# A change to a kernel

A Trainium2 kernel in raw Bass. Each change is traced through the code before it is run; then its result is given, and at the end why.

## The inputs

From the reference program:

~~~python
D_MODEL = 1024
BATCH = 1
SEQ = 1024
DEPTH = 1
CHUNK = 64
D_MIX = D_MODEL
ATT_HEADS = 8
ATT_KV_HEADS = 2
ATT_GROUP = ATT_HEADS // ATT_KV_HEADS
ATT_HEAD_DIM = 64
WINDOW = 128
WINDOW_CHUNKS = WINDOW // CHUNK
ATT_WIDTH = ATT_HEADS * ATT_HEAD_DIM
ATT_KV_WIDTH = ATT_KV_HEADS * ATT_HEAD_DIM
M_HEADS = 4
M_QK_DIM = 64
M_V_DIM = 128
M_QK_WIDTH = M_HEADS * M_QK_DIM
M_WIDTH = M_HEADS * M_V_DIM
CONV_K = 4
D_FF = ((8 * D_MODEL + 3 * 256 - 1) // (3 * 256)) * 256
SPLIT_SIZES = (ATT_WIDTH, ATT_KV_WIDTH, ATT_KV_WIDTH,
               M_QK_WIDTH, M_QK_WIDTH, M_WIDTH, M_WIDTH, M_HEADS, M_HEADS)
D_IN_PROJ = sum(SPLIT_SIZES)
EPS = 1e-6
kernel_name = "hymba_swa_sink_mlstm_swiglu"
_drawn_inputs = setup_inputs
def setup_inputs(seed: int = 0) -> dict:
    key = jax.random.key(seed)
    ks = jax.random.split(key, 20)
    n = jax.random.normal
    f32 = jnp.float32
    x = n(ks[0], (BATCH, SEQ, D_MODEL), f32)
    g_mix = 1.0 + 0.02 * n(ks[1], (DEPTH, D_MODEL), f32)
    w_in = n(ks[2], (DEPTH, D_MODEL, D_IN_PROJ), f32) * D_MODEL ** -0.5
    b_i = 0.1 * n(ks[3], (DEPTH, M_HEADS), f32)
    b_f = jnp.linspace(3.0, 6.0, M_HEADS, dtype=f32)[None, :] + 0.1 * n(ks[4], (DEPTH, M_HEADS), f32)
    b_gates = jnp.concatenate([b_i, b_f], axis=-1)
    conv_qk = n(ks[5], (DEPTH, CONV_K, 2 * M_QK_WIDTH), f32) * CONV_K ** -0.5
    q_norm_gain = 1.0 + 0.02 * n(ks[6], (DEPTH, ATT_HEAD_DIM), f32)
    k_norm_gain = 1.0 + 0.02 * n(ks[7], (DEPTH, ATT_HEAD_DIM), f32)
    attn_sinks = n(ks[8], (DEPTH, ATT_HEADS), f32)
    g_attn_out = 1.0 + 0.02 * n(ks[9], (DEPTH, ATT_WIDTH), f32)
    g_mlstm_out = 1.0 + 0.02 * n(ks[10], (DEPTH, M_WIDTH), f32)
    w_out = n(ks[11], (DEPTH, D_MIX, D_MODEL), f32) * D_MIX ** -0.5
    g_ffn = 1.0 + 0.02 * n(ks[12], (DEPTH, D_MODEL), f32)
    w_gate = n(ks[13], (DEPTH, D_MODEL, D_FF), f32) * D_MODEL ** -0.5
    w_up = n(ks[14], (DEPTH, D_MODEL, D_FF), f32) * D_MODEL ** -0.5
    w_down = n(ks[15], (DEPTH, D_FF, D_MODEL), f32) * D_FF ** -0.5
    return {"x": x, "g_mix": g_mix, "w_in": w_in, "b_gates": b_gates, "conv_qk": conv_qk,
            "q_norm_gain": q_norm_gain, "k_norm_gain": k_norm_gain, "attn_sinks": attn_sinks,
            "g_attn_out": g_attn_out, "g_mlstm_out": g_mlstm_out, "w_out": w_out,
            "g_ffn": g_ffn, "w_gate": w_gate, "w_up": w_up, "w_down": w_down}
def setup_inputs(seed=0):
    import zlib
    import numpy as np
    out = dict(_drawn_inputs(seed))
    spreads = {}
    factors = {'q_norm_gain': 5.648,
     'k_norm_gain': 6.176,
     'g_attn_out': 5.147,
     'g_mlstm_out': 5.089,
     'g_ffn': 5.124}
    for name, (base, spread) in spreads.items():
        noise = np.random.default_rng([zlib.crc32(name.encode()), seed]).standard_normal(out[name].shape)
        drawn = base * np.exp(spread * noise) if base else spread * noise
        out[name] = __import__('jax').numpy.asarray(drawn.astype(out[name].dtype))
    for name, factor in factors.items():
        out[name] = (out[name] * factor).astype(out[name].dtype)
    return out
~~~

## The kernel

This version passes the check below. Parts that the changes do not touch are left out, as marked.

~~~python
from contextlib import ExitStack
import numpy as np
import concourse.bass as bass
from concourse import mybir
ALU = mybir.AluOpType
ACT = mybir.ActivationFunctionType
AX = mybir.AxisListType
F32 = mybir.dt.float32
F32R = mybir.dt.float32r
P = 128
CHUNK = 64
HEADS = 8
KV = 2
HD = 64
MH = 4
DK = 64
DV = 128
TAPS = 4
EPS = 1e-6
NEG = -1.0e30
C_TRI, C_BIAS, C_FIRST, C_END = 0, 128, 640, 1152
G_CONV, G_OUT, G_K, G_Q, G_ROWS = 0, 16, 24, 25, 26
G_MIX, G_EPS, G_COLS = 26, 34, 35
# ... lines 24 to 38 left out
def hymba_block(nc, x, g_mix, w_in, b_gates, conv_qk, q_gain, k_gain, sinks,
                g_att, g_ml, w_out, g_ffn, w_gate, w_up, w_down, consts, x_cols, out):
    S, D = x.shape[1], x.shape[2]
    DFF = w_gate.shape[2]
    T = S // P
    K = D // P
    N = 512
    F = DFF // P
    H = S // 2
    JS = F // 2
    AQ, AK = 0, HEADS * HD
    MQ = AK + 2 * KV * HD
    MV = MQ + 2 * MH * DK
    MO = MV + MH * DV
    GATES = MO + MH * DV
    NKV = 2 * MH + 2 * KV * HD
    RING, RAW = 16, 2
    GROUPS = 7
    UNITS = 5 * T
    ALL = GROUPS * T
    BY_ACT = 2 * K
# ... lines 60 to 71 left out
    with ctx:
        base = [(nc.sbuf_base + 31) // 32 * 32]
        def place(name, shape, dt=F32, at=None):
            size = 4 * int(np.prod(shape[1:]))
            start = base[0] if at is None else at
            assert start + size <= nc.sbuf_usable_end, (name, start + size - nc.sbuf_usable_end)
            t = nc.alloc_sbuf_tensor_at(name, list(shape), dt, offset=start)
            end = (start + size + 31) // 32 * 32
            if at is None:
                base[0] = end
            return t, end
        def sem(name):
            return ctx.enter_context(nc.semaphore(name))
# ... lines 85 to 127 left out
        J = base[0]
# ... lines 129 to 142 left out
        qi, e = place("qi", [P, 2, P], at=e)
        cst, e = place("cst", [P, 2, DV + 1], at=e)
        msq, e = place("msq", [P, MH * DV], at=e)
        sig0, _ = place("sig0", [P, N], at=J)
# ... lines 147 to 149 left out
        G = j_end
# ... lines 151 to 154 left out
        V = g_end
# ... lines 156 to 163 left out
        Z = e
        E = v_end
# ... lines 166 to 174 left out
        qkT, e = place("qkT", [P, 4, S], at=E)
        mvx, e = place("mvx", [P, T, MH, DV + 1], at=e)
        bias, e = place("bias", [P, 2, N], at=E)
        qT0, e = place("qT0", [P, 4, P], at=e)
# ... lines 179 to 187 left out
        SIDE = 4 * 4 * H
# ... lines 189 to 196 left out
        SLOT = 2 * 4 * N
        UPPER = [Z + 4 * SIDE, Z + 4 * SIDE + SLOT, V]
        LOWER = [W1 + 2 * SIDE + SLOT * i for i in range(4)] + [R0, M1 + SIDE, M1 + SIDE + SLOT]
# ... lines 200 to 202 left out
        LAST_LOW = M1 + SLOT
# ... lines 204 to 222 left out
        banks = [ctx.enter_context(nc.psum_tensor(f"banks{i}", [P, 2, N], F32)) for i in range(4)]
        bank = [banks[i // 2][:, i % 2, :] for i in range(8)]
# ... lines 225 to 251 left out
        dve_step = sem("dve_step")
# ... lines 253 to 287 left out
        it_exp = sem("it_exp")
        d_masked = sem("d_masked")
        kw_ready = sem("kw_ready")
        scd_ready = sem("scd_ready")
        sig_ready = sem("sig_ready")
        num_done = sem("num_done")
        cup_done = sem("cup_done")
        c_ready = sem("c_ready")
        mh_ready = sem("mh_ready")
        ssb_done = sem("ssb_done")
        pq_ready = sem("query_squares")
# ... lines 299 to 360 left out
        def slice_source(n):
            g, k = 1 + n // K, n % K
            if g == 1:
                return [((0, 8), w_in_k[k, :, GATES:GATES + 8]),
                        ((8, NKV), w_in_k[k, :, AK:AK + 2 * KV * HD])]
            if g < 5:
                c = {2: MV, 3: MO, 4: AQ}[g]
                return [((0, N), w_in_k[k, :, c:c + N])]
            return [((0, N), w_out_k[k, :, (g - 5) * N:(g - 4) * N])]
        NS = 6 * K
        def raw_count(n):
            return sum(16 * len(slice_source(m)) for m in range(K + n % RAW, n + 1, RAW))
        SILU_AT = (T + 4, T + 6, 2 * T, 2 * T + 1)
        PARAMS = 10
        EARLY_HIGH = ([(0, 1), (0, 2)], [(0, 6), (0, 5)], [(0, 7), (0, 3)], [(0, 4)], [], [(1, 1), (1, 2)], [], [])
        FORMS = (1, 2, 6, 5, 7, 3, 4)
        A_HI = (1, 2, 4, 6, 5, 7, 3)
        QUADS = [("gate", 0), ("up", 0)]
# ... lines 379 to 381 left out
        NQ = len(QUADS)
        GU = {kq: n for n, kq in enumerate(x for x in QUADS if x[0] != "down")}
        def at_form(f):
            return FORMS.index(f)
        SLOTS = [{1: 0, 2: 1, 7: 3, 3: 4, 5: 5, 6: 6, 4: 7},
# ... lines 387 to 396 left out
        QA, QB = NQ - 2, NQ - 1
        LAST_SUMS = [(QA, 5), (QA, 6), (QA, 4), (QB, 5), (QB, 6), (QB, 4), (QA, 7), (QB, 7)]
        LAST_HIGH = [(QA, 1), (QA, 2), (QA, 6), (QA, 5), (QB, 1), (QB, 2), (QA, 4), (QB, 6), (QB, 5), (QB, 4),
                     (QA, 7), (QA, 3), (QB, 7), (QB, 3)]
        LAST_LOWS = [(QA, 1), (QA, 2), (QB, 1), (QB, 2), (QA, 6), (QB, 6), (QA, 5), (QB, 5),
                     (QA, 7), (QB, 7), (QA, 3), (QB, 3), (QA, 4), (QB, 4)]
        LAST_PRODUCTS = [(QA, 1), (QA, 2), (QB, 1), (QB, 2)] + [(q, f) for f in FORMS[2:] for q in (QA, QB)]
        def sum_count(q, f):
            if q >= QA:
                return 4 * QA + LAST_SUMS.index((q, f)) + 1
            if q == 1:
                return 4 * q + {5: 1, 6: 2, 4: 3, 7: 4}[f]
            return 4 * q + {5: 1, 6: 2, 7: 3, 4: 4}[f]
        def high_count(q, f):
            return 7 * QA + LAST_HIGH.index((q, f)) + 1 if q >= QA else 7 * q + at_form(f) + 1
        def low_count(q, f):
            return 7 * QA + LAST_LOWS.index((q, f)) + 1 if q >= QA else 7 * q + at_form(f) + 1
        def slot(q, f):
            return SLOTS[q][f]
        def last_user(q, f):
            for before in range(q - 1, -1, -1):
                for form in reversed(FORMS):
                    if SLOTS[before][form] == SLOTS[q][f]:
                        return before, form
            return None
        def product(g, f):
            n = at_form(f)
            if g == 0:
                return (1, 3)[n] if n < 2 else n + 3
            if g == 1:
                return (2, 4)[n] if n < 2 else n + 8
            return 7 * g + n + 1
        def copy_of(g, n):
            return ((1, 3, 4), (2, 5, 6))[g][n] if g < 2 else 3 * g + n + 1
        def add_of(g, n):
            return ((1, 3, 4), (2, 5, 6))[g][n] if g < 2 else 3 * g + n + 1
        def slot_free(engine, q, f):
            if q == QB:
                engine.wait_ge(gu_done, product(GU["up", JS - 1], 5 if f in (5, 6, 4) else 6))
            user = last_user(q, f)
            if user is None:
                return
            kind, j = QUADS[user[0]]
            if kind == "down":
                engine.wait_ge(dn_done, 14 * j + 2 * at_form(user[1]) + 2)
            else:
                engine.wait_ge(gu_done, product(GU[kind, j], user[1]))
        def block_source(q, r, c):
            kind, j = QUADS[q]
            f = j + c * JS
            if kind == "down":
                f = j + r * JS
                return w_down_r[f * P:(f + 1) * P, c * N:(c + 1) * N]
            w = w_gate_k if kind == "gate" else w_up_k
            return w[:, 4 * r:4 * r + 4, f * P:(f + 1) * P]
        def bcast(ap, n):
            return ap.unsqueeze(len(ap.shape)).to_broadcast(list(ap.shape) + [n])
        nm_dram = nc.dram_tensor("nm_rows", [T, MH * P], F32, kind="Internal").ap()
        rstd_dram = nc.dram_tensor("rstd_rows", [2, H], F32, kind="Internal").ap()
        block = ctx.enter_context(nc.Block())
        @block.sync
        def _(sp):
            def load_x(i):
                sp.dma_start(x_in[i][:, :, :], x_p[:, 2 * i:2 * i + 2, :]).then_inc(x_in_s[i], 16)
            def load_x_second(i):
                sp.dma_start(actT_raw[:, 1, 4 * i:4 * i + 4, :],
                             x_cols_k[:, 4 * i:4 * i + 4, H:S]).then_inc(xc1_s[i], 16)
            for k in range(K):
                sp.dma_start(actT_raw[:, 0, k, :], x_cols_k[:, k, 0:H]).then_inc(xc_s if k == 0 else w0_s[k], 16)
                sp.dma_start(w0_raw[:, k, :], w_in_k[k, :, MQ:MQ + N]).then_inc(w0_s[k], 16)
                if k == 3:
# ... lines 468 to 470 left out
                    for i, g in enumerate((g_att, g_ml)):
                        rows = slice(G_OUT + 4 * i, G_OUT + 4 * i + 4)
                        sp.dma_start(prow[rows, :], g.rearrange("a (k p) -> (a k) p", p=P)).then_inc(par_s, 16)
                    for half in range(2):
                        sp.dma_start(prow[G_K:G_K + 1, half * HD:(half + 1) * HD], k_gain).then_inc(par_s, 16)
# ... lines 476 to 487 left out
            def load_nm(t):
                if t >= 2:
                    sp.wait_ge(it_exp, t - 1)
                    sp.wait_ge(d_sum, t - 1)
                sp.dma_start(nm_b[t % 2][:, :],
                             nm_dram[t:t + 1, :].to_broadcast([P, MH * P])).then_inc(nm_s[t % 2], 16)
            for n in range(K, NS):
# ... lines 495 to 510 left out
                if n == 4 * K + 4:
                    sp.wait_ge(mh_ready, T)
                    sp.wait_ge(num_done, T)
                    for i, c in enumerate((C_FIRST, C_BIAS)):
                        sp.dma_start(bias[:, i, :], consts[:, c:c + N]).then_inc(late_s, 16)
# ... lines 516 to 521 left out
            def block_load(q, r, c, f, done):
                s = slot(q, f)
                if q == 0 and f == 7:
                    sp.wait_ge(wb_done, T)
                if q == 1 and s == AT_ACT:
                    sp.wait_ge(wb_done, T + 4)
                slot_free(sp, q, f)
                src = block_source(q, r, c)
                dst = wr_raw[s][:, :]
                if len(src.shape) == 3:
                    dst = dst.rearrange("p (k n) -> p k n", k=4)
                sp.dma_start(dst, src).then_inc(done, 16)
# ... lines 534 to 542 left out
            def store(t, half, added_):
                sp.wait_ge(down_add, 14 * (JS - 2) + added_)
                sp.dma_start(out_t[t, :, half * N:(half + 1) * N],
                             x1[:, t, half * N:(half + 1) * N]).then_inc(out_s, 16)
# ... lines 547 to 556 left out
        def _(pool):
# ... lines 558 to 575 left out
            def exponents(t):
# ... lines 577 to 579 left out
                else:
                    pool.wait_ge(scd_ready, t)
                for h in range(MH):
                    c = t * MH + h
# ... lines 584 to 590 left out
            def normalise(t):
                pool.wait_ge(p_inv, t + 1)
                nc.gpsimd.tensor_tensor(prob[t % 2][:, 0:4, :], prob[t % 2][:, 0:4, :], bcast(dsum[:, 0:4], P),
                                        ALU.mult).then_inc(p_ready[0], 1)
            def add_squares(t):
                pool.wait_ge(sqa_done, t + 1)
                nc.gpsimd.tensor_tensor(sqb[:, 0:2 * P], sqb[:, 0:2 * P], sqb[:, 2 * P:4 * P],
                                        ALU.add).then_inc(sqa_half, 1)
                pool.wait_ge(sqa_half, t + 1)
                nc.gpsimd.tensor_tensor(sqb[:, 0:P], sqb[:, 0:P], sqb[:, P:2 * P],
                                        ALU.add).then_inc(sqa_added, 1)
# ... lines 602 to 607 left out
            for n in range(NS):
                g = 1 + n // K
                if g >= 3 and n % K == 0:
                    pool.wait_ge(unit_done, (g - 2) * T)
                if n == 4 * K:
# ... lines 613 to 620 left out
            def block_sum(q, f, a, b):
                if q == 1 and slot(q, f) == LAST_UPPER:
                    pool.wait_ge(h2_tp, 2 * (T - 1))
                slot_free(pool, q, f)
                nc.gpsimd.tensor_tensor(wr_raw[slot(q, f)][:, :], wr_raw[slot(q, a)][:, :],
                                        wr_raw[slot(q, b)][:, :], ALU.subtract).then_inc(wsum, 1)
            def block_low(q, f):
                pool.wait_ge(wf_hi, high_count(q, f))
                s = slot(q, f)
                nc.gpsimd.tensor_tensor(wr_lo[s][:, :], wr_raw[s][:, :], wr_hi[s][:, :].bitcast(F32),
                                        ALU.subtract).then_inc(wf_lo, 1)
# ... lines 632 to 687 left out
            for f in (7, 3, 4):
                block_low(QA, f)
                block_low(QB, f)
        @block.tensor
        def _(pe):
            def three(ps, x_hi, x_lo, wh, wl, first, last, more=False):
                nc.tensor.matmul(ps, x_hi, wh, start=first, stop=False, skip_group_check=more)
                nc.tensor.matmul(ps, x_hi, wl, start=False, stop=False, skip_group_check=more)
                return nc.tensor.matmul(ps, x_lo, wh, start=False, stop=last, skip_group_check=more)
            def transpose_tile(t):
                for b in range(2):
                    if t >= 1:
                        pe.wait_ge(h2_raw, 2 * (t - 1) + b + 1)
                        pe.wait_ge(h2_split, min(2 * (t - 1) + b + 1, T))
                    if b == 0:
                        pe.wait_ge(h2_ready, t + 1)
                    for j in range(4):
                        last = nc.tensor.transpose(bank[2 + b][:, j * P:(j + 1) * P],
                                                   h2buf[t % 2][:, (4 * b + j) * P:(4 * b + j + 1) * P],
                                                   ident[:, :])
                    last.then_inc(h2_tp, 1)
            def unit(U):
# ... lines 710 to 718 left out
                for k in range(K):
                    if k == K // 2 and U >= 4 * T + 4:
                        att_prob_transposes(U - 4 * T - 4)
                    if t == 0:
# ... lines 723 to 728 left out
            def mq_half(b):
                for k in range(K):
                    x_hi, x_lo = actT_hi[:, b, k, :], actT_lo[:, b, k, :]
                    if (b, k) == (0, 6):
                        pe.wait_ge(gains_ready, 1)
                        pe.wait_ge(par_s, 16 * PARAMS)
                        nc.tensor.transpose(bank[7][:, 0:G_ROWS], prow[:, :],
                                            ident[0:G_ROWS, 0:G_ROWS]).then_inc(gains_tp, 1)
                    pe.wait_ge(h_hi, K * b + k + 1)
                    if b == 0:
                        pe.wait_ge(w0_hi, k + 1)
                    for f in range(4):
                        if b == 1 and (k, f) == (0, 3):
                            pe.wait_ge(gains_ready, 2)
                        nc.tensor.matmul(bank[4 * b + f][:, :], w_hi[:, k, f * P:(f + 1) * P], x_hi,
                                         start=k == 0, stop=False)
                    pe.wait_ge(h_split, K * b + k + 1)
                    for f in range(4):
                        nc.tensor.matmul(bank[4 * b + f][:, :], w_hi[:, k, f * P:(f + 1) * P], x_lo,
                                         start=False, stop=False)
                    if b == 0:
                        pe.wait_ge(w0_ready, k + 1)
                    for f in range(4):
                        last = nc.tensor.matmul(bank[4 * b + f][:, :], w_lo[:, k, f * P:(f + 1) * P], x_hi,
                                                start=False, stop=k == K - 1)
                last.then_inc(mq_done, 1)
            def mlstm_scores(t):
                if t >= 1:
                    pe.wait_ge(scd_ready, t)
                a = slice(t * P, (t + 1) * P)
                for h in range(MH):
                    rows = slice((h % 2) * DK, (h % 2 + 1) * DK)
                    last = nc.tensor.matmul(bank[4 + h % 2][:, (h // 2) * P:(h // 2 + 1) * P],
                                            qkT[rows, 2 + h // 2, a], qkT[rows, h // 2, a], start=True, stop=True)
                last.then_inc(sc_done, 1)
            def mlstm_key_transposes(t):
                if t >= 1:
                    pe.wait_ge(kw_ready, t)
                a = slice(t * P, (t + 1) * P)
                for p in range(2):
                    last = nc.tensor.transpose(bank[2][:, p * P:(p + 1) * P], qkT[:, 2 + p, a], ident[:, :])
                last.then_inc(kt_done, 1)
            def value_region(pair):
                return slice(pair * (DV + 1), (pair + 1) * (DV + 1))
            def mlstm_values(t):
                pe.wait_ge(scd_ready, t + 1)
                if t >= 1:
                    pe.wait_ge(mh_ready, t)
                for pair in range(MH // 2):
                    for i in range(2):
                        last = nc.tensor.matmul(bank[6 + i][:, value_region(pair)], scd[:, 2 * pair + i, :],
                                                mvx[:, t, 2 * pair + i, :], start=pair == 0,
                                                stop=t == 0 and pair == 1, skip_group_check=True)
                if t == 0:
                    last.then_inc(num_done, 1)
            def mlstm_states(t):
                pe.wait_ge(c_ready, t + 1)
                for pair in range(MH // 2):
                    for i in range(2):
                        rows = slice(i * DK, (i + 1) * DK)
                        last = nc.tensor.matmul(bank[6 + i][:, value_region(pair)], qi[rows, pair, :],
                                                cst[rows, pair, :], start=False, stop=pair == 1,
                                                skip_group_check=True)
                last.then_inc(num_done, 1)
            def mlstm_updates(t):
                pe.wait_ge(c_ready, t + 1)
                for h in range(MH):
                    rows = slice((h % 2) * DK, (h % 2 + 1) * DK)
                    last = nc.tensor.matmul(bank[3][rows, (h // 2) * (DV + 1):(h // 2 + 1) * (DV + 1)],
                                            kw[:, h, :], mvx[:, t, h, :], start=True, stop=True)
                last.then_inc(cup_done, 1)
            def att_sumsq(t):
                pe.wait_ge(sqa_added, t + 1)
                if t >= 1:
                    pe.wait_ge(ssa_ready, t)
                pe.wait_ge(pTd, min(t + 2, T))
                nc.tensor.matmul(bank[7][:, 0:1], sqb[:, 0:P], ones[:, 0:1], start=True,
                                 stop=True).then_inc(ssa_mm, 1)
            def att_transposes(t):
                pe.wait_ge(qn_ready, t + 1)
                if t >= 4:
                    pe.wait_ge(mixa_ready, t - 3)
                blocks = bank[2][:, :].rearrange("p (b c i n) -> p b c i n", b=2, c=2, i=2)
                for i in range(4):
                    last = nc.tensor.transpose(blocks[:, i // 2, :, i % 2, :],
                                               qn[:, i, :, :].rearrange("p a b -> p (a b)"), ident[:, :])
                last.then_inc(q_tp, 1)
                if t >= 1:
                    pe.wait_ge(mixb_ready, t)
                for kk in range(4):
                    last = nc.tensor.transpose(bank[3][:, kk * P:(kk + 1) * P],
                                               mh[:, t, kk * P:(kk + 1) * P], ident[:, :])
                last.then_inc(mh_tp, 1)
            def att_scores(t):
                pe.wait_ge(qT_ready, t + 1)
                if t >= 1:
                    pe.wait_ge(s_evac, t)
                q = qT[t % 2]
                for c2 in range(2):
                    start = t * P + c2 * CHUNK
                    for b in range(2):
                        o = (c2 * 2 + b) * P
                        for kv, done in ((0, s_kv0), (1, s_kv1)):
                            rows = slice(kv * HD, (kv + 1) * HD)
                            last = nc.tensor.matmul(bank[4 + kv][:, o:o + P], q[rows, 2 * b + c2, :],
                                                    kT[rows, start:start + P], start=True, stop=True)
                            if (c2, b) == (1, 1):
                                last.then_inc(done, 1)
            def att_prob_transposes(t):
                if t >= 2:
                    pe.wait_ge(ssa_ready, t - 1)
                for kv in range(KV):
                    pe.wait_ge(p_ready[kv], t + 1)
                    if t >= 1:
                        pe.wait_ge((pTa, pTd)[kv], t)
                    for j in range(4):
                        last = nc.tensor.transpose(bank[6 + kv][:, j * P:(j + 1) * P],
                                                   prob[t % 2][:, kv * 4 + j, :], ident[:, :])
                last.then_inc(pt_done, 1)
            def att_values(t):
# ... lines 849 to 856 left out
                for c2 in range(2):
                    for kv in range(KV):
# ... lines 859 to 862 left out
                        for i2 in range(2):
                            rows = slice(i2 * HD, (i2 + 1) * HD)
                            b0 = kv * 4 + c2 * 2
                            rhs = pT[t % 2][:, b0:b0 + 2, i2 * CHUNK:(i2 + 1) * CHUNK]
                            o = bank[2][rows, kv * 2 * P:(kv + 1) * 2 * P].rearrange("p (b n) -> p b n", b=2)
                            last = nc.tensor.matmul(o[:, :, c2 * CHUNK:(c2 + 1) * CHUNK], v, rhs,
                                                    start=True, stop=True)
                last.then_inc(pv_done, 1)
            def out_unit(U):
# ... lines 872 to 876 left out
                for part, done in ((0, wa_done), (1, wb_done)):
                    if part == 1 and U - 4 * T - 4 < T:
                        att_prob_transposes(U - 4 * T - 4)
                    if j == 0:
# ... lines 881 to 890 left out
                    last.then_inc(done, 1)
            def keep_warm(n, width):
                for _ in range(n):
                    nc.tensor.matmul(bank[7][:, 0:width * P], ones[:, :],
                                     ones[:, :].unsqueeze(1).to_broadcast([P, width, P]), start=True, stop=True)
            pe.wait_ge(ones_set, 1)
            keep_warm(1, 4)
            pe.wait_ge(ident_set, 1)
            pe.wait_ge(gmix_s, 16)
            nc.tensor.transpose(bank[4][:, 0:K], grow[:, :], ident[0:K, 0:K]).then_inc(gains_tp, 1)
            keep_warm(4, 1)
            mq_half(0)
            mq_half(1)
            for U in range(T, ALL):
                g, t = U // T, U % T
                if U < UNITS:
                    unit(U)
                else:
                    out_unit(U)
                if U == 2 * T + 2:
                    pe.wait_ge(lf_ready, 1)
                    nc.tensor.matmul(bank[5][:, 0:32], tri[:, :], lf[:, :], start=True, stop=True)
                    nc.tensor.matmul(bank[5][:, 32:64], ones[:, :], lf[:, :], start=True,
                                     stop=True).then_inc(bcum_mm, 1)
                if U == 2 * T + 3:
                    pe.wait_ge(u_ready, 1)
                    nc.tensor.transpose(bank[6][0:32, 0:P], u_col[:, :], ident[:, :]).then_inc(uT_tp, 1)
                    pe.wait_ge(kn_ready, 1)
                    for b in range(2):
                        for j in range(4):
                            last = nc.tensor.transpose(bank[2 + b][:, j * P:(j + 1) * P],
                                                       kvs[:, 4 * b + j, 2 * MH:2 * MH + KV * HD], ident[:, :])
                    last.then_inc(kT_tp, 1)
                if U == 2 * T + 4:
                    pe.wait_ge(umax_ready, 1)
                    nc.tensor.matmul(bank[7][:, 0:32], ones[0:32, :], diag[:, :], start=True,
                                     stop=True).then_inc(umax_mm, 1)
                if U == 2 * T + 5:
                    pe.wait_ge(nm_ready, 1)
                    nc.tensor.transpose(bank[6][:, 0:32], nM[:, :], ident[0:32, 0:32]).then_inc(nm_tp, 1)
                s = U - 3 * T
                if s == 0:
                    pe.wait_ge(gates_done, 1)
                    pe.wait_ge(qk_ready, 4)
                    pe.wait_ge(acc_free[1], T)
                if 1 <= s <= T:
                    mlstm_values(s - 1)
                if 0 <= s < T - 1:
                    mlstm_key_transposes(s)
                if 2 <= s <= T:
                    mlstm_states(s - 1)
                if 0 <= s < T:
                    mlstm_scores(s)
                if 1 <= s < T:
                    mlstm_updates(s - 1)
                s = U - 4 * T
                if s == 1:
                    pe.wait_ge(c_ready, T)
                    pe.wait_ge(mh_ready, T)
                if 0 <= s - 1 < T:
                    att_transposes(s - 1)
                if 0 <= s - 2 < T:
                    att_scores(s - 2)
                if 0 <= s - 4 < T:
                    att_values(s - 4)
                if 0 <= s - 5 < T:
                    att_sumsq(s - 5)
                s = U - 6 * T
                if s == 1:
                    pe.wait_ge(ssa_ready, T)
                if s >= 1:
                    transpose_tile(s - 1)
            def half_product(ps, q, f, start, tile=None, second_half=0):
                pe.wait_ge(wf_lo, low_count(q, f))
                s = slot(q, f)
                for k in range(4):
                    if k == 2 and second_half:
                        pe.wait_ge(h2_flo, second_half)
                    if k == 2 and tile is not None:
                        transpose_tile(tile)
                    c = slice(k * P, (k + 1) * P)
                    last = three(ps, wr_hi[s][:, c], wr_lo[s][:, c], hf_hi[f][:, k, :], hf_lo[f][:, k, :],
                                 start and k == 0, k == 3, not start)
                last.then_inc(gu_done, 1)
            def first_gate_up():
                gate, up, e, f_ = bank[4][:, :], bank[7][:, :], bank[5][:, :], bank[6][:, :]
                gate_f = bank[0][:, :]
                pe.wait_ge(h2_split, T)
                half_product(gate, 0, 1, True)
                half_product(up, 1, 1, True, T - 1)
                half_product(e, 0, 2, True)
                half_product(f_, 1, 2, True)
                pe.wait_ge(copied, copy_of(0, 0))
                pe.wait_ge(h2_flo, 3)
                half_product(gate, 0, 6, False)
                pe.wait_ge(wa_free, 2 * T)
                pe.wait_ge(h2_flo, 4)
                half_product(gate_f, 0, 5, True)
                pe.wait_ge(copied, copy_of(0, 1))
                pe.wait_ge(h2_flo, 5)
                half_product(gate, 0, 7, False)
                pe.wait_ge(copied, copy_of(0, 2))
                pe.wait_ge(h2_flo, 6)
                half_product(gate_f, 0, 3, False)
                pe.wait_ge(added, add_of(0, 1))
                pe.wait_ge(h2_flo, 7)
                half_product(gate, 0, 4, False, second_half=8)
                pe.wait_ge(copied, copy_of(1, 0))
                half_product(up, 1, 6, False)
                pe.wait_ge(added, add_of(1, 0))
                half_product(f_, 1, 5, True)
                pe.wait_ge(copied, copy_of(1, 1))
                half_product(up, 1, 7, False)
                pe.wait_ge(copied, copy_of(1, 2))
                half_product(f_, 1, 3, False)
                pe.wait_ge(added, add_of(1, 1))
                half_product(up, 1, 4, False)
            def gate_up(q, kind, j):
                g = GU[kind, j]
# ... lines 1010 to 1012 left out
                else:
                    pe.wait_ge(act_raw, 8 * (j - 1) + 4)
                if kind == "up" and QUADS[q - 1][0] == "down":
                    pe.wait_ge(down_add, 14 * QUADS[q - 1][1] + 12)
                half_product(d, q, 1, True)
                pe.wait_ge(added, add_of(g - 1, 0))
                half_product(e, q, 2, True)
                pe.wait_ge(copied, copy_of(g, 0))
                half_product(d, q, 6, False)
                pe.wait_ge(added, add_of(g - 1, 2))
                half_product(f_, q, 5, True)
                pe.wait_ge(copied, copy_of(g, 1))
                half_product(d, q, 7, False)
                pe.wait_ge(copied, copy_of(g, 2))
                half_product(f_, q, 3, False)
                pe.wait_ge(added, add_of(g, 1))
                half_product(d, q, 4, False)
            def down(q, j):
                b = 0
                for n, f in enumerate(FORMS):
# ... lines 1033 to 1036 left out
                    for t in range(4):
                        if t % 2 == 0:
                            if n >= 2:
                                pe.wait_ge(down_add, 14 * j + 2 * n - 3 + t // 2)
                            elif j >= 1 and n == 0:
                                pe.wait_ge(down_add, 14 * j - 1 + t // 2)
                            elif j == 0 and n == 0 and t == 0:
                                pe.wait_ge(added, add_of(0, 2))
                            elif j >= 1 and n == 1 and QUADS[q - 1][0] == "down":
                                pe.wait_ge(down_add, 14 * j - 3 + t // 2)
                        if n == 1 and t == 0:
                            g = max(GU[kq] for kq in QUADS[:q] if kq[0] != "down")
                            pe.wait_ge(added, 3 * g + 3)
                            pe.wait_ge(silu_done, 4 * (max(x for k_, x in QUADS[:q] if k_ == "gate") + 1))
                        if n == 1 and t == 3 - 1:
                            pe.wait_ge(act_raw, 8 * max(x for k_, x in QUADS[:q] if k_ == "up") + 4)
                        a = slice(t * P, (t + 1) * P)
                        last = three(bank[first + t][:, :], af_hi[b][f][:, a], af_lo[b][f][:, a],
                                     wr_hi[s][:, :], wr_lo[s][:, :], f in (1, 2, 5), True, f not in (1, 2, 5))
                        if t % 2 == 1:
                            last.then_inc(dn_done, 1)
            def down_pair(j):
                for q, f in LAST_PRODUCTS:
# ... lines 1060 to 1063 left out
                    s = slot(q, f)
                    new = b == 0 and f in (1, 2, 5)
                    for t in range(4):
                        if b == 0 and t % 2 == 0:
                            if n >= 2:
                                pe.wait_ge(down_add, 14 * j + 2 * n - 3 + t // 2)
# ... lines 1070 to 1077 left out
                        last = three(bank[first + t][:, :], af_hi[b][f][:, a], af_lo[b][f][:, a],
                                     wr_hi[s][:, :], wr_lo[s][:, :], new, b == 1, f not in (1, 2, 5))
                        if b == 1 and (t % 2 == 1 or f == FORMS[-1]):
                            last.then_inc(dn_done, 1)
            first_gate_up()
# ... lines 1083 to 1093 left out
        def _(act):
            steps = [0]
            def step(ins):
                steps[0] += 1
                ins.then_inc(act_step, 1)
            def link(ins):
                step(ins)
                act.wait_ge(act_step, steps[0])
            def inverse_root(out_, sumsq, n):
                link(nc.scalar.activation(out_, sumsq, ACT.Ln, bias=eps_t[0:sumsq.shape[0], 0:1], scale=1.0 / n))
                return nc.scalar.activation(out_, out_, ACT.Exp, scale=-0.5)
            eps_t = cols[:, G_EPS:G_EPS + 1]
            def square_sum(t):
                act.wait_ge(x_in_s[t // 2], 16)
                if t >= 1:
                    act.wait_ge(x_sq, t)
                nc.scalar.activation(junk[:, :], x_in[t // 2][:, t % 2, :], ACT.Square,
                                     accum_out=stat[:, t:t + 1]).then_inc(x_sq, 1)
            def row_scales(b):
                act.wait_ge(x_sq, 4 * b + 4)
                tt = slice(4 * b, 4 * b + 4)
                inverse_root(rstd[:, tt], stat[:, tt], D).then_inc(rstd_ready, 1)
            def store_rows(b):
                act.wait_ge(rstd_turned, b + 1)
                if b == 1:
                    act.wait_ge(rstd_s, 16)
                rows = rstd_dram[b:b + 1, :].rearrange("a (t q j) -> q (a t) j", q=4, j=32)
                for q in range(4):
                    act.dma_start(rows[q], rpadT[32 * q:32 * q + 4, b, :]).then_inc(rows_stored, 16)
            def load_rows(b):
                act.wait_ge(rows_stored, 16 * 4 * (b + 1))
                act.dma_start(rstd_b[:, b * H:(b + 1) * H],
                              rstd_dram[b:b + 1, :].to_broadcast([P, H])).then_inc(rstd_s, 16)
            def x_high(b, k):
                if b == 1:
                    act.wait_ge(xc1_s[k // 4], 16)
                elif k == 0:
                    act.wait_ge(xc_s, 16)
                else:
                    act.wait_ge(w0_s[k], 16 * 2)
                nc.scalar.activation(actT_hi[:, b, k, :], actT_raw[:, b, k, :], ACT.Copy,
                                     scale=cols[:, G_MIX + k:G_MIX + k + 1]).then_inc(h_hi, 1)
            def form_tile(t):
                for b in range(2):
                    act.wait_ge(h2_tp, 2 * t + b + 1)
                    a = slice(t % 4 * P, (t % 4 + 1) * P)
                    ps = bank[2 + b][:, :].rearrange("p (k n) -> p k n", k=4)
                    if t < 4:
                        nc.scalar.activation(hf_hi[1 + b][:, :, a], ps, ACT.Copy)
                    f = ((6, 3) if t < 4 else (7, 4))[b]
                    nc.scalar.activation(hf_raw[f][:, :, a], ps, ACT.Copy).then_inc(h2_raw, 1)
            def form_high(f, a):
                nc.scalar.activation(hf_hi[f][:, :, a], hf_raw[f][:, :, a], ACT.Copy).then_inc(h2_fhi, 1)
            def weight_high(q, f):
                n = 16 * (q // 2 + 1)
                if f == 1:
                    act.wait_ge(b11_s[q % 2], n)
                elif f == 2:
                    act.wait_ge(b21_s[q % 2], n)
                elif f == 3:
                    act.wait_ge(b22_s[q % 2], n)
                else:
                    act.wait_ge(wsum, sum_count(q, f))
                s = slot(q, f)
                nc.scalar.activation(wr_hi[s][:, :], wr_raw[s][:, :], ACT.Copy).then_inc(wf_hi, 1)
            def w0_high(k):
                act.wait_ge(w0_s[k], 16 * (1 if k == 0 else 2))
                nc.scalar.activation(w_hi[:, k, :], w0_raw[:, k, :], ACT.Copy).then_inc(w0_hi, 1)
            def w_high(n):
                g, k = 1 + n // K, n % K
                width = NKV if g == 1 else N
                if g == 1:
                    act.wait_ge(w1_s, 16 * 2)
                    w = w1_raw[:, k, :]
                else:
                    act.wait_ge(raw_s[n % RAW], raw_count(n))
                    w = w_raw[:, n % RAW, 0:width]
                nc.scalar.activation(w_hi[:, (g * K + k) % RING, 0:width], w, ACT.Copy).then_inc(w_act_hi, 1)
# ... lines 1172 to 1198 left out
            def evacuate(U):
# ... lines 1200 to 1206 left out
                elif g == 2:
                    if t == 0:
                        act.wait_ge(mq_evac, 8)
                        act.wait_ge(gains_tp, 2)
                    nc.scalar.activation(mvx[:, t, :, 0:DV], ps[:, :].rearrange("p (h d) -> p h d", h=MH),
                                         ACT.Copy, scale=r_).then_inc(free, 1)
                elif g == 3:
                    if t == 0:
                        act.wait_ge(gates_done, 1)
                    if t >= 2:
                        act.wait_ge(mh_ready, t - 1)
                    if t == 0:
                        act.wait_ge(nrstd_ready, 1)
# ... lines 1220 to 1229 left out
            def state_squares(t):
                act.wait_ge(mh_ready, t + 1)
                if t == 0:
                    act.wait_ge(it_exp, 1)
                nc.scalar.activation(msq[:, :], mh[:, t, :], ACT.Square,
                                     accum_out=ss2[:, t, 1:2]).then_inc(ssb_done, 1)
                act.wait_ge(ssb_done, t + 1)
            for U in range(T, ALL):
# ... lines 1238 to 1268 left out
                if 0 <= s < T:
# ... lines 1270 to 1272 left out
                    if s >= 1:
                        act.wait_ge(scd_ready, s)
                    for h in range(MH):
                        rows = slice((h % 2) * DK, (h % 2 + 1) * DK)
                        last = nc.scalar.activation(itr[rows, h // 2, :], nm_b[s % 2][rows, h * P:(h + 1) * P],
                                                    ACT.Exp, bias=mm[rows, s, h:h + 1])
                    last.then_inc(it_exp, 1)
                if 1 <= s < T:
# ... lines 1281 to 1353 left out
            def copy_product(dst, src, count):
                act.wait_ge(gu_done, count)
                nc.scalar.activation(dst[:, :], src[:, :], ACT.Copy).then_inc(copied, 1)
            def silu_of(dst, src):
                nc.scalar.activation(dst[:, :], src[:, :], ACT.Silu).then_inc(silu_done, 1)
            def act_high(j, f):
                n = {1: 1, 4: 2, 2: 3, 5: 5, 6: 6, 3: 7, 7: 8}[f]
                b = 1 if j == JS - 1 else 0
                act.wait_ge(act_raw, 8 * j + n)
                nc.scalar.activation(af_hi[b][f][:, :], af_raw[b][f][:, :], ACT.Copy).then_inc(act_hi_s, 1)
# ... lines 1364 to 1389 left out
            def act_up(q, j):
                g = GU["up", j]
                b = 1 if j == JS - 1 else 0
                copy_product(af_raw[b][1], bank[7], 7 * g + 1)
                weight_high(q + 1, 1)
                weight_high(q + 1, 2)
                copy_product(af_raw[b][2], bank[7], 7 * g + 3)
                copy_product(af_raw[b][4], bank[6], 7 * g + 4)
                if q + 1 == QA:
                    return
                for f in FORMS[2:]:
                    weight_high(q + 1, f)
            def act_last():
                for q, f in LAST_HIGH[2:7]:
                    weight_high(q, f)
                for f in A_HI[:3]:
                    act_high(JS - 1, {1: 1, 2: 2, 4: 4}[f])
                for q, f in LAST_HIGH[7:10]:
                    weight_high(q, f)
                for f in A_HI[3:]:
                    act_high(JS - 1, f)
                for q, f in LAST_HIGH[10:]:
                    weight_high(q, f)
# ... lines 1413 to 1448 left out
            def act_down(q, j):
                for f in FORMS:
                    weight_high(q + 1, f)
# ... lines 1452 to 1464 left out
        def _(dve):
            steps = [0]
            V_ = nc.vector
            def step(ins):
                steps[0] += 1
                ins.then_inc(dve_step, 1)
            def link(ins):
                step(ins)
                dve.wait_ge(dve_step, steps[0])
            def x_low(b, k):
                dve.wait_ge(h_hi, K * b + k + 1)
                V_.scalar_tensor_tensor(actT_lo[:, b, k, :], actT_raw[:, b, k, :], cols[:, G_MIX + k:G_MIX + k + 1],
                                        actT_hi[:, b, k, :].bitcast(F32), ALU.mult,
                                        ALU.subtract).then_inc(h_split, 1)
            def mq_rows(b):
                dve.wait_ge(rstd_s, 16 * (b + 1))
                dve.wait_ge(mq_done, b + 1)
                for f in range(4):
                    V_.tensor_tensor(rawT[:, f, 3 + b * H:3 + (b + 1) * H], bank[4 * b + f][:, :],
                                     rstd_b[:, b * H:(b + 1) * H], ALU.mult).then_inc(mq_evac, 1)
            def form_tile(t):
                a = slice(t % 4 * P, (t % 4 + 1) * P)
                for b in range(2):
                    dve.wait_ge(h2_raw, 2 * t + b + 1)
                    V_.tensor_tensor(hf_lo[1 + b][:, :, a], bank[2 + b][:, :].rearrange("p (k n) -> p k n", k=4),
                                     hf_hi[1 + b][:, :, a].bitcast(F32), ALU.subtract).then_inc(h2_split, 1)
            def combine(t, f, x, y, op):
                a = slice(t % 4 * P, (t % 4 + 1) * P)
                V_.tensor_tensor(hf_raw[f][:, :, a], hf_raw[x][:, :, a], hf_raw[y][:, :, a],
                                 op).then_inc(h2_sum, 1)
            def first_sums(t):
                dve.wait_ge(h2_raw, 2 * t + 2)
                combine(t, 5, 7, 4, ALU.add)
                combine(t, 7, 6, 7, ALU.subtract)
            def last_sums(t):
                n = 4 * (t - 4)
                dve.wait_ge(h2_sum, n + 2)
                combine(t, 6, 5, 6, ALU.subtract)
                dve.wait_ge(h2_sum, n + 3)
                combine(t, 3, 3, 6, ALU.subtract)
            def form_low(f, a, count, k=slice(0, 4)):
                dve.wait_ge(h2_fhi, count)
                V_.tensor_tensor(hf_lo[f][:, k, a], hf_raw[f][:, k, a], hf_hi[f][:, k, a].bitcast(F32),
                                 ALU.subtract).then_inc(h2_flo, 1)
            def normed(t):
                dve.wait_ge(r2_ready, t + 1)
                if t >= 2:
                    dve.wait_ge(h2_tp, 2 * (t - 1))
                V_.scalar_tensor_tensor(h2buf[t % 2][:, :], x1[:, t, :], rstd[:, t:t + 1], g_row[:, :],
                                        ALU.mult, ALU.mult).then_inc(h2_ready, 1)
            def w0_low(k):
                dve.wait_ge(w0_hi, k + 1)
                V_.tensor_tensor(w_lo[:, k, :], w0_raw[:, k, :], w_hi[:, k, :].bitcast(F32),
                                 ALU.subtract).then_inc(w0_ready, 1)
# ... lines 1519 to 1529 left out
            def turn_scales(b):
                dve.wait_ge(rstd_ready, b + 1)
                link(V_.tensor_copy(rpad[:, b, 0:4], rstd[:, 4 * b:4 * b + 4]))
                V_.transpose(rpadT[:, b, :], rpad[:, b, :]).then_inc(rstd_turned, 1)
            def convolution(f, b):
                y = qkT[:, f, b * H:(b + 1) * H]
                link(V_.tensor_scalar(y, rawT[:, f, b * H:(b + 1) * H], cols[:, f:f + 1], None, ALU.mult))
                for i in range(1, TAPS):
                    ins = V_.scalar_tensor_tensor(y, rawT[:, f, b * H + i:b * H + i + H],
                                                  cols[:, 4 * i + f:4 * i + f + 1], y, ALU.mult, ALU.add)
                    if i < TAPS - 1:
                        link(ins)
                    elif b == 0:
                        step(ins)
                    else:
                        ins.then_inc(conv_ready, 1)
            def query_stats(t):
                dve.wait_ge(pq_ready, t + 1)
                if t >= 1:
                    dve.wait_ge(q_rs, t)
                V_.tensor_reduce(qss[:, :], pq[:, :].rearrange("p (h d) -> p h d", h=HEADS), AX.X,
                                 ALU.add).then_inc(q_stat, 1)
# ... lines 1552 to 1593 left out
            for U in range(T, ALL):
# ... lines 1595 to 1684 left out
                if 1 <= s <= T:
                    tt = s - 1
                    dve.wait_ge(num_done, tt + 1)
                    if tt == 0:
                        dve.wait_ge(enm_done, 1)
# ... lines 1690 to 1698 left out
                    for h in range(MH):
# ... lines 1700 to 1703 left out
                        if h < MH - 1:
                            step(ins)
                    ins.then_inc(mh_ready, 1)
                    if tt < T - 1:
                        dve.wait_ge(cup_done, tt + 1)
# ... lines 1709 to 1713 left out
                if 0 <= s < T:
                    if s < T - 1:
                        dve.wait_ge(kt_done, s + 1)
                        V_.tensor_tensor(kw[:, :, :], bank[2][:, 0:MH * DK].rearrange("p (h d) -> p h d", h=MH),
                                         bcast(wexp[:, s * MH:(s + 1) * MH], DK), ALU.mult).then_inc(kw_ready, 1)
                    dve.wait_ge(it_exp, s + 1)
                    step(V_.tensor_tensor(qi[:, :, :], qkT[:, 0:2, s * P:(s + 1) * P], itr[:, :, :], ALU.mult))
# ... lines 1721 to 1821 left out
            def add_product(dst, src, count):
                dve.wait_ge(gu_done, count)
                V_.tensor_tensor(dst[:, :], src[:, :], dst[:, :], ALU.add).then_inc(added, 1)
            def gated(j, b, f, src):
                V_.tensor_tensor(af_raw[b][f][:, :], src[:, :], sg[f][:, :], ALU.mult).then_inc(act_raw, 1)
# ... lines 1827 to 1841 left out
            def act_low(j, f):
                b = 1 if j == JS - 1 else 0
                dve.wait_ge(act_hi_s, 7 * j + A_HI.index(f) + 1)
                V_.tensor_tensor(af_lo[b][f][:, :], af_raw[b][f][:, :], af_hi[b][f][:, :].bitcast(F32),
                                 ALU.subtract).then_inc(act_lo_s, 1)
# ... lines 1847 to 1913 left out
            def add_down(j, n, f):
                rows = 0 if f in (1, 2, 6, 3) else 4
                half = {1: 0, 2: 0, 6: 1, 3: 1, 5: 1, 7: 1, 4: 0}[f]
                first = 0 if f in (1, 6, 7, 4) else 2
                for h in range(2):
                    dve.wait_ge(dn_done, 14 * j + 2 * n + h + 1)
                    if n >= 1 or j >= 1:
                        dve.wait_ge(down_add, 14 * j + 2 * n + h - 1)
                    xs = x1[:, rows + 2 * h:rows + 2 * h + 2, half * N:(half + 1) * N]
                    V_.tensor_tensor(xs, banks[first + h][:, :, :], xs, ALU.add).then_inc(down_add, 1)
            def dve_down(j):
                for n, f in enumerate(FORMS):
                    add_down(j, n, f)
# ... lines 1927 to 1949 left out
NAMES = ["x", "g_mix", "w_in", "b_gates", "conv_qk", "q_norm_gain", "k_norm_gain", "attn_sinks",
         "g_attn_out", "g_mlstm_out", "w_out", "g_ffn", "w_gate", "w_up", "w_down"]
def kernel(**inputs):
# ... lines 1953 to 1956 left out
    for name in NAMES:
        a = np.ascontiguousarray(inputs[name])
        arrays[f"in_{name}"] = a
        args.append(nc.dram_tensor(f"in_{name}", a.shape, mybir.dt.from_np(a.dtype), kind="ExternalInput").ap())
    arrays["consts"] = constants()
    args.append(nc.dram_tensor("consts", arrays["consts"].shape, F32, kind="ExternalInput").ap())
    arrays["x_cols"] = np.ascontiguousarray(inputs["x"][0].T)
    args.append(nc.dram_tensor("x_cols", arrays["x_cols"].shape, F32, kind="ExternalInput").ap())
    out = nc.dram_tensor("out", inputs["x"].shape, F32, kind="ExternalOutput").ap()
# ... lines 1966 to 1969 left out
~~~

## The check

Each version is built for the chip and then run in the instruction-level simulator with its race detector on. The run must end, and the outputs must be finite and agree with the reference within bounds. A version can fail by a data race, a semaphore race, a deadlock, NaN or inf, wrong values, a read of memory that it has not written, or a refusal by the build. The simulator fills memory that was never written with NaN and refuses most reads of bytes that still belong to an earlier tile.

## Change 1, to the kernel above

~~~diff
--- before.py
+++ after.py
@@ -772,26 +772,25 @@
                 return slice(pair * (DV + 1), (pair + 1) * (DV + 1))
             def mlstm_values(t):
                 pe.wait_ge(scd_ready, t + 1)
-                if t >= 1:
-                    pe.wait_ge(mh_ready, t)
                 for pair in range(MH // 2):
                     for i in range(2):
                         last = nc.tensor.matmul(bank[6 + i][:, value_region(pair)], scd[:, 2 * pair + i, :],
-                                                mvx[:, t, 2 * pair + i, :], start=pair == 0,
-                                                stop=t == 0 and pair == 1, skip_group_check=True)
-                if t == 0:
-                    last.then_inc(num_done, 1)
+                                                mvx[:, t, 2 * pair + i, :], start=t == 0 and pair == 0,
+                                                stop=pair == 1, skip_group_check=True)
+                last.then_inc(num_done, 1)
             def mlstm_states(t):
                 pe.wait_ge(c_ready, t + 1)
+                pe.wait_ge(mh_ready, t)
+                pe.wait_ge(scd_ready, t + 1)
                 for pair in range(MH // 2):
                     for i in range(2):
                         rows = slice(i * DK, (i + 1) * DK)
-                        last = nc.tensor.matmul(bank[6 + i][:, value_region(pair)], qi[rows, pair, :],
-                                                cst[rows, pair, :], start=False, stop=pair == 1,
-                                                skip_group_check=True)
-                last.then_inc(num_done, 1)
+                        nc.tensor.matmul(bank[6 + i][:, value_region(pair)], qi[rows, pair, :],
+                                         cst[rows, pair, :], start=pair == 0, stop=False,
+                                         skip_group_check=True)
             def mlstm_updates(t):
                 pe.wait_ge(c_ready, t + 1)
+                pe.wait_ge(kw_ready, t + 1)
                 for h in range(MH):
                     rows = slice((h % 2) * DK, (h % 2 + 1) * DK)
                     last = nc.tensor.matmul(bank[3][rows, (h // 2) * (DV + 1):(h // 2 + 1) * (DV + 1)],
@@ -933,16 +932,16 @@
                     pe.wait_ge(gates_done, 1)
                     pe.wait_ge(qk_ready, 4)
                     pe.wait_ge(acc_free[1], T)
+                if 1 <= s < T:
+                    mlstm_updates(s - 1)
+                if 2 <= s <= T:
+                    mlstm_states(s - 1)
+                if 0 <= s < T:
+                    mlstm_scores(s)
                 if 1 <= s <= T:
                     mlstm_values(s - 1)
                 if 0 <= s < T - 1:
                     mlstm_key_transposes(s)
-                if 2 <= s <= T:
-                    mlstm_states(s - 1)
-                if 0 <= s < T:
-                    mlstm_scores(s)
-                if 1 <= s < T:
-                    mlstm_updates(s - 1)
                 s = U - 4 * T
                 if s == 1:
                     pe.wait_ge(c_ready, T)
~~~

### Trace

1. The hunks, with T = S/P = 8 tiles.
   - `mlstm_values`: drops `wait_ge(mh_ready, t)`. `start` becomes true only at t == 0, pair 0; `stop` is set on every pair 1; `num_done` is now incremented for every t. Banks 6 and 7.
   - `mlstm_states`: gains waits on `mh_ready` t and `scd_ready` t+1. `start=pair == 0`, `stop=False`, no increment. Banks 6 and 7; reads qi, cst.
   - `mlstm_updates`: gains a wait on `kw_ready` t+1. Bank 3; reads kw, mvx; increments `cup_done`.
   - Call order: was values(s-1), key_transposes(s), states(s-1), scores(s), updates(s-1). It becomes updates(s-1), states(s-1), scores(s), values(s-1), key_transposes(s).

2. Written-bits of banks 6 and 7. At s=1, values(0) runs alone.
   - Its pair 0 matmul has start set, clears the bits of the whole bank, and writes columns 0..128.
   - Pair 1 has start clear, finds clear bits at columns 129..257, and overwrites.
   - At s=2, states(1) pair 0 clears and writes, and pair 1 overwrites. Then values(1) runs with start false in both regions and adds.
   - The Trainium skill's PSUM page gives exactly this rule: clear the whole 2 KiB bank, then add where the bit is set.
   - Loop index i selects bank 6 or 7, so neither clear touches the other's sum. At s=8, states(7) then values(7) repeat it. Each numerator is state part plus score part, only summed in the other order.

3. Count of `num_done`. Before: one from values(0), one from each of states(1..7), 8 in all. After: one from each of values(0..7), again 8. The DVE wait `num_done, tt + 1` and the sync wait `num_done, T` are both reachable. All increments come from one engine, and the last matmul of the tile carries each one.

4. Does states(t) overwrite a numerator that the Vector engine still reads? Its first write at t=1 follows `pe.wait_ge(mh_ready, t)`. The increment sits on the last `mh` op of tile t-1. values(t) has lost that wait, but it follows states(t) on the PE for every t >= 1. At t = 0 there is no previous numerator, and the s == 0 waits still stand ahead of it. Closed by the moved wait.

5. Do the inputs of states(t) exist? The qi write has only `step(...)`, with no named semaphore. Formerly values(t) ran first and supplied `scd_ready` t+1. That wait is now written inside states(t) beside `c_ready` t+1, so states still carries both waits. The increments of `c_ready` and `scd_ready` are in omitted lines, but the set of conditions before states(t) keeps `c_ready` t+1, `scd_ready` t+1 and `mh_ready` t.

6. updates(t) moves to the front and loses the inherited `scd_ready` t+1 and `mh_ready` t.
   - It reads kw. Formerly key_transposes(t+1) gave `kw_ready` t+1; it is now explicit. For t=0 the value is 1, from DVE block 0; for t=6 it is 7. The producer runs for s = 0..6, so it reaches 7.
   - It writes bank 3. The state read of tile t-1 comes in the tt = t-1 branch, after `cup_done` t. The kw op of block t is printed after that branch, and its increment is what `kw_ready` t+1 sees. Vector is a strict FIFO, and `c_ready` t+1 is retained too.
   - For t=0, bank 3 last held the key transposes from U = 19; updates(0) runs at U = 25. The reader of those is not printed. The s == 0 waits on `gates_done`, `qk_ready` and `acc_free[1]` remain ahead of it.

7. Since updates(s-1) now precedes states(s-1), `cup_done` s no longer implies that cst has been read. Can the Vector engine rewrite cst under states(s-1)? In block s the printed code waits `num_done, tt + 1` before it waits `cup_done, tt + 1`. With s=2 that is `num_done` 2, from the last matmul of values(1), which follows states(1). The skill says matmuls complete in program order. The code after `cup_done` is omitted but lies behind both waits, so a rewrite placed there is ordered. The same `num_done` protects qi and scd, written later in block s.

8. kw and bank 2. DVE writes kw(s) after `cup_done` s, so updates(s-1) has finished reading the old value. key_transposes(s) writes bank 2 after `kw_ready` s, when kw(s-1) has been taken from the bank. `kt_done` s+1 is awaited before the next read. Both pairs are unchanged by the new position at the end.

9. scores(s) now comes before values(s-1). It writes banks 4 and 5 after `scd_ready` s. This is the wait that values(s-1) also needs, so no new condition blocks values. scores(0) before key_transposes(0) uses banks 4/5 against bank 2; neither has a wait at s = 0.

10. Deadlock walk.
   - Block 0: the PE does scores(0) and key_transposes(0). DVE gets `kt_done` 1 and produces `kw_ready` 1; `scd_ready` 1 follows from block 0's scores.
   - Block 1, PE: updates(0) needs `c_ready` 1 and `kw_ready` 1. scores(1) needs `scd_ready` 1, values(0) the same, key_transposes(1) needs `kw_ready` 1. DVE then passes `num_done` 1, `cup_done` 1 and `kt_done` 2.
   - Could `c_ready` 1 itself need `num_done` 1? updates(0) used to follow values(0), so this edge is new. For t >= 1, states(t) used to wait `c_ready` t+1 before giving `num_done` t+1, so later values come before that wait. The first increment is unprinted, and updates(0) used it before `cup_done` 1. No printed line puts it behind `num_done` 1.
   - Block 4: updates(3) and states(3) need `c_ready` 4, `kw_ready` 4, `mh_ready` 3, `scd_ready` 4, all of DVE block 3 or earlier. values(3) gives `num_done` 4.
   - Block 8: states(7) needs `c_ready` 8, `mh_ready` 7, `scd_ready` 8. values(7) gives `num_done` 8, and there is no update. No cycle in the printed lines.

11. Reuse of memory at the end. The sync engine loads bias over qkT after `mh_ready` T and `num_done` T. The last matmul of values(7) follows every PE read of qkT and mvx in this phase: scores(7), key_transposes(6), updates(6). `wait_ge(c_ready, T)` and `wait_ge(mh_ready, T)` still guard the attention phase's use of banks 2 to 7.

12. Legality. Operands, shapes and row slices are those already used; only flags, waits, increments and order differ. The half-height state matmuls still put i=0 in bank 6 and i=1 in bank 7, and `skip_group_check=True` stays on every matmul of both groups.

13. Weighing. No certain fault was found. The riskiest access is the rewrite of cst against states(t) once updates(t) comes first; `dve.wait_ge(num_done, tt + 1)` ahead of the `cup_done` wait closes it. The remaining doubt is the unprinted place of the first `c_ready` increment. The forecast is that this version passes.

Verdict before the run: it passes the check (chance of passing: 90 in 100).

### Result

The version passed the check. It also gave the right result on a Trainium2 chip.

## Why change 1 passed

A near version failed with a data race:

~~~text
RaceCondition: Single-core race (core 0)
READ(qi_106) without proper synchronization with prior op WRITE(qi_106) which is DVE instruction #133, but this READ is only synchronized with DVE instructions through #132.
Prior Instruction I-9451 : DVE TensorTensor wait:S[it_exp]>=2 out=[dt.float32@qi_106_set:[[256, 128], [1, 256]]] in=[dt.float32@qkT_128_set+128:[[4096, 128], [1024, 2], [1, 128]], dt.float32@itr_104_set:[[256, 128], [1, 256]]] op=AluOpType.mult  update:S[dve_step]++1
[cut]
~~~

From that version to this one:

~~~diff
--- before.py
+++ after.py
@@ -782,4 +782,5 @@
                 pe.wait_ge(c_ready, t + 1)
                 pe.wait_ge(mh_ready, t)
+                pe.wait_ge(scd_ready, t + 1)
                 for pair in range(MH // 2):
                     for i in range(2):
~~~

The place most easily broken is the read of `qi` in `mlstm_states(t)`. The Vector engine writes `qi` last among the printed ops of its block, after the `kw` op that gives `kw_ready`, and that write carries only `step(...)`. In the passing kernel `mlstm_values(t)` ran first on the PE, and its `pe.wait_ge(scd_ready, t + 1)` covered the states. The change moves the values behind the states, so that cover goes. The added `pe.wait_ge(scd_ready, t + 1)` restores it.

The near version differs only in lacking that line. Its message names the pair: a read of `qi_106` against DVE instruction #133, a TensorTensor waiting `S[it_exp]>=2`, which is the write for tile 1. The read was ordered only through #132, so `c_ready`, `mh_ready` and `kw_ready` (waited in `mlstm_updates(1)` just before) stop short of it. Likely #132 is the `kw` op. The deciding rule, that a read in another engine needs a wait reaching its writer, comes from the message and the code.

The sum itself holds by the Trainium skill's PSUM page: states pair 0 clears the bank's bits, pair 1 overwrites, and the values then add. Reuse of `cst`, `qi` and both banks is closed by `num_done` on the last values matmul and by `mh_ready` t before the states.

The trace in hindsight. The forecast was right. Step 5 decided it: it saw that the `qi` write has no named semaphore and that `scd_ready` t+1 stays ahead of the states. It did not show that the other waits fall short; the near run does.

Step 6 is false in "Formerly key_transposes(t+1) gave `kw_ready` t+1": for t = 6 `mlstm_key_transposes(7)` never runs, as the call needs s < 7. There `scd_ready` 7, in `mlstm_values(6)` and `mlstm_scores(7)`, stood before the update, beside `c_ready` 7 and `mh_ready` 6.

Steps 5, 7 and 10 rested on left-out Vector lines for the increments of `scd_ready` and `c_ready` and the `cst` write. The result settles that the first `c_ready` does not wait for `num_done` 1, and that no race on `cst` or bank 3 was reported.

To carry over. When matmul groups are reordered on the PE, list the waits each moved group inherited from the group that ran before it, and check that a remaining wait reaches the last writer of every operand, above all one whose write increments only a step counter.
